# A change to a kernel

A Trainium2 kernel in raw Bass. Each change is traced through the code before it is run; then its result is given, and at the end why.

## The inputs

From the reference program:

~~~python
D_MODEL = 1024
BATCH = 1
SEQ = 256
DEPTH = 1
CHUNK = 64
EPS = 1e-6
A_HEADS = 8
A_DK = 128
A_DV = 128
A_QK = A_HEADS * A_DK
A_V = A_HEADS * A_DV
CONV_W = 4
CONV_CH = 2 * A_QK + A_V
B_HEADS = 8
B_DK = 128
B_DV = 128
B_K = B_HEADS * B_DK
B_V = B_HEADS * B_DV
IN_SPLITS = (A_QK, A_QK, A_V, A_HEADS, A_HEADS, A_V, B_K, B_V, B_K, B_V, D_MODEL, D_MODEL)
IN_WIDTH = 3 * A_QK + 2 * A_V + 2 * A_HEADS + 2 * B_K + 2 * B_V + 2 * D_MODEL
N_KEYS = 128
N_EXPERTS = N_KEYS * N_KEYS
P_HEADS = 8
P_DKEY = 256
P_DHALF = P_DKEY // 2
P_TOPK = 16
P_TOKEN_BLOCK = 128
DEPTH_2 = 2
N_MIXERS = 2
N_POOL_LAYERS = (DEPTH_2 + 1) // 2
N_ATTN_LAYERS = DEPTH_2 // 2
ALPHA = (2.0 * DEPTH_2) ** 0.25
BETA = (8.0 * DEPTH_2) ** -0.25
LN_EPS = 1e-5
POOL_WINDOWS = (2, 4, 8, 16)
N_GROUPS = len(POOL_WINDOWS)
GROUP_W = D_MODEL // N_GROUPS
HEAD_DIM = 64
N_HEADS = D_MODEL // (2 * HEAD_DIM)
V_DIM = 2 * HEAD_DIM
D_ATTN = N_HEADS * V_DIM
Q_BLOCK = 128
NUM_BUCKETS = 32
def setup_inputs(seed=0):
    out = dict(first_inputs(seed))
    for name, value in second_inputs(seed + 1).items():
        if name != "x":
            out[name + "_2"] = value
    return out
def setup_inputs(seed=0):
    import zlib
    import numpy as np
    out = dict(_drawn_inputs(seed))
    spreads = {}
    factors = {'a_onorm': 3.794,
     'b_lower_bound': 4.545,
     'b_onorm': 3.921,
     'final_norm': 2.739,
     'pool_scale_2': 8.0,
     'subln_g_2': 8.0}
    for name, (base, spread) in spreads.items():
        noise = np.random.default_rng([zlib.crc32(name.encode()), seed]).standard_normal(out[name].shape)
        drawn = base * np.exp(spread * noise) if base else spread * noise
        out[name] = jnp.asarray(drawn.astype(out[name].dtype))
    for name, factor in factors.items():
        out[name] = (out[name] * factor).astype(out[name].dtype)
    return out
~~~

## The kernel

This version passes the check below. Parts that the changes do not touch are left out, as marked.

~~~python
from contextlib import ExitStack
import numpy as np
import concourse.bass as bass
from concourse import mybir
F32 = mybir.dt.float32
I32 = mybir.dt.int32
U32 = mybir.dt.uint32
ALU = mybir.AluOpType
ACT = mybir.ActivationFunctionType
AX_X = mybir.AxisListType.X
P = 128
D = 1024
T = 256
TILES = T // P
# ... lines 15 to 51 left out
PLAN += WEIGHTS[[x for x, _ in WEIGHTS].index("ff0"):]
# ... lines 53 to 88 left out
    m = np.stack(groups, 1).astype(np.float32)
    return np.ascontiguousarray(m.reshape(TILES, P, len(WINDOWS), T).transpose(1, 0, 2, 3))
def rel_bucket(n):
    large = 16 + (np.log(np.maximum(n, 1) / 16) / np.log(8.0) * 16).astype(np.int64)
    return np.where(n < 16, n, np.minimum(large, 31))
PARTS = 10
GATE_A, Q_A, K_A, V_A, F_B, I_B, Q_B, GATE_B, MIX_A, MIX_B = range(PARTS)
SCRATCH = TILES * PARTS * D
STATE_A, STATE_B, KEPT_IN = 12, 13, 14
KEPT = SCRATCH + D * KEPT_IN
NORM_G, NORM_B = SCRATCH + 10 * D, SCRATCH + 11 * D
LOW_0, LOW_1 = KEPT, SCRATCH + D * STATE_B
POOL_AT = SCRATCH
H2, DIAGS = MIX_A, MIX_B
A_LOG, IOTA = 256, 720
ONCE = ("bt_done", "bt", "zeros", "exp_a", "z_abs", "ln", "beta", "low_diff", "q_dec", "kb", "k_dec", "q_dec_b", "k_dec_b", "low", "lam_sums", "lam_exp")
PER_TILE = {"squares": 2, "norm_root": 2, "unit_rows": 2, "N_l": LEVELS, "both": 2 * LEVELS, "sum_read": 2, "p": 2 * HEADS,
            "best_less_max": 5, "gate_exp": 5, "experts_named": 5, "gates_made": 5}
class Signal:
    def __init__(self, ctx, nc, name):
        self.sem = ctx.enter_context(nc.semaphore(name))
        self.base = 0
    def count(self, n):
        return self.sem, self.base + n
class Chain:
    def __init__(self, ctx, nc, name):
        self.sem = ctx.enter_context(nc.semaphore(name))
        self.n, self.turn = 0, 0
    def next(self):
        self.n += 1
        return self.sem
    def made(self, behind=0):
        return self.sem, self.turn + (self.n - behind)
# ... lines 122 to 143 left out
class Core:
    def __init__(self, nc, ctx, dram):
# ... lines 146 to 153 left out
        self.small = self.sb("small", [P, 768])
# ... lines 155 to 169 left out
        self.x_loaded = sig("x_loaded")
# ... lines 171 to 186 left out
        self.dve_chain = Chain(ctx, nc, "dve_chain")
# ... lines 188 to 191 left out
    def next(self, name):
        if name not in self.named:
            self.named[name] = Signal(self.ctx, self.nc, name)
        self.raised[name] = self.raised.get(name, 0) + 1
        return self.named[name].sem
    def count(self, name, n=1):
        if name not in self.named:
            self.named[name] = Signal(self.ctx, self.nc, name)
        return self.named[name].count(n)
# ... lines 201 to 204 left out
    def up(self, name):
        self.risen[name] = self.risen.get(name, 0) + 1
        return self.flag(name)
    def at(self, name, m=0, n=1):
        return self.flag(name), PER_TILE.get(name, 1) * m + n
# ... lines 210 to 217 left out
        for at, row in ((NORM_G, f"ln_{name[:-1]}_g{name[-1]}"), (NORM_B, f"ln_{name[:-1]}_b{name[-1]}")):
# ... lines 219 to 236 left out
        at = WALL_AT[first:first + max(n, 0)]
# ... lines 238 to 383 left out
def read_turned_tile(c, act, dst, nth):
    for n in (0, 2):
        act.wait_ge(*c.turned.count(2 * nth + n // 2 + 1))
# ... lines 387 to 391 left out
def read_turned(c, eng, dst, nth):
    for n in range(4):
        eng.wait_ge(*c.turned.count(4 * nth + n + 1))
# ... lines 395 to 399 left out
def rms_norm(c, first=False):
    nc = c.nc
    g, squared = c.area(NORM_G, D), c.area(10 * D, TILES, D)
    out = c.area(6 * D, TILES, D) if first else c.x
    row_in = c.ahead_loaded.base
    stat = c.small[:, 0:16]
    squares, variance, root, scale = (stat[:, 2 * n:2 * n + 2] for n in range(4))
    loads = 16 * 4 if first else 0
    with nc.Block() as block:
        @block.sync
        def _(sp):
            if first:
                for m in range(TILES):
                    sp.dma_start(c.x[:, m, :], c.dram["x"][m]).then_inc(c.x_loaded.sem, 16)
                sp.dma_start(g, c.dram["norm1"]).then_inc(c.loaded.sem, 16)
                sp.dma_start(c.mat("ident"), c.dram["mats"][:, MAT["ident"], :]).then_inc(c.loaded.sem, 16)
                sp.dma_start(c.w_conv[:, :, :], c.dram["w_conv"]).then_inc(c.loaded.sem, 16)
                sp.dma_start(c.w_bt[:, :, :], c.dram["w_bt"]).then_inc(c.loaded.sem, 16)
                for n in range(2):
                    sp.dma_start(c.panels[:, n, :], c.dram["wall"][n]).then_inc(c.panel_loaded[n].sem, 16)
            else:
                for dst, src in ((c.area(POOL_AT, TILES * len(WINDOWS), T),
                                  c.dram["pool_m"].rearrange("p m g t -> p (m g) t")),
                                 (c.area(POOL_AT + 8 * T, 2 * len(WINDOWS), 2 * P),
                                  c.dram["pool_w"].rearrange("p g k n -> p (g k) n")),
                                 (c.area(POOL_AT + 8 * T + 16 * P, D), c.dram["rows"][ROW["pool_scale"]])):
                    sp.dma_start(dst, src).then_inc(c.pool_loaded.sem, 16)
        @block.scalar
        def _(act):
            if first:
                for n in range(4):
                    act.sem_inc(c.bank_read[n].sem, 1)
# ... lines 432 to 451 stand in the diff
                dve.wait_ge(c.ahead_loaded.sem, row_in)
# ... lines 453 to 458 stand in the diff
                pe.wait_ge(*c.loaded.count(loads))
                for m in range(TILES):
                    pe.wait_ge(*c.count("normed", m + 1))
                turn(c, pe, out)
    c.loaded.base += loads
    if first:
        c.turned.base += 4
    c.end_stage()
class Project:
    def __init__(self, c):
        self.raw = c.area(SCRATCH, 3 * HEADS, T + 4)
        self.main = c.main[:, 0:SCRATCH].rearrange("p (m n t) -> p m n t", m=TILES, t=P)
        self.bt = c.ps[:, 4, 0:32]
def project_sync(c, sp):
    for dst, src in ((c.mats[:, 1:, :], c.dram["mats"][:, 1:, :]), (c.masks[:, :, :], c.dram["masks"]),
                     (c.onorm[:, :, :], c.dram["onorms"]), (c.small[:, A_LOG:A_LOG + 8], c.dram["a_log"]),
                     (c.small[:, A_LOG + 8:A_LOG + 16], c.dram["dt_bias"]),
                     (c.small[:, IOTA:IOTA + TOPK], c.dram["iota"]),
# ... lines 477 to 480 left out
def project_tensor(c, pe):
# ... lines 482 to 488 left out
    pe.wait_ge(*c.consts_loaded.count(16 * 8))
def project_scalar(c, act):
    t = Project(c)
    act.wait_ge(*c.at("zeros"))
    def silu(n):
        act.wait_ge(*c.at("conv", 0, n + 1))
        x = t.main[:, :, HEADS * (Q_A + n):HEADS * (Q_A + n + 1), :]
        act.activation(x, x, ACT.Silu).then_inc(c.act_chain.next(), 1)
# ... lines 497 to 511 left out
    act.wait_ge(*c.act_chain.made())
    act.wait_ge(*c.consts_loaded.count(16 * 8))
def project_vector(c, dve):
    t = Project(c)
    dve.memset(t.raw[:, :, 0:3], 0.0).then_inc(c.up("zeros"), 1)
    for q in range(COUNT["conv"]):
        for j in range(2):
# ... lines 519 to 521 left out
            for tap in range(CONV_W):
                for k in range(2):
# ... lines 524 to 528 left out
                    else:
                        dve.wait_ge(*c.dve_chain.made(behind=1))
                        ins = dve.scalar_tensor_tensor(out=out, in0=src, scalar=w, in1=out,
                                                       op0=ALU.mult, op1=ALU.add)
                    ins.then_inc(c.dve_chain.next(), 1)
        if q % 2:
            dve.wait_ge(*c.dve_chain.made())
            dve.memset(c.small[:, 700:701], 0.0).then_inc(c.up("conv"), 1)
    dve.wait_ge(*c.consts_loaded.count(16 * 8))
    dve.wait_ge(*c.at("bt"))
class Units:
    def __init__(self, c, names):
        self.c, self.names = c, list(names)
        self.at = {x: i for i, x in enumerate(self.names)}
# ... lines 543 to 549 left out
    def emptied(self, name):
        assert self.names[self.n] == name, (name, self.names[self.n])
        u = self.at[name]
        return self.c.pair_read[u % 2].count(u // 2)
# ... lines 554 to 556 left out
    def full(self, name):
        u = self.at[name]
        return self.c.pair_full[u % 2].count(u // 2 + 1)
    def freed(self, name):
        return self.c.pair_read[self.at[name] % 2].sem
    def read_out(self, name):
        u = self.at[name]
        return self.c.pair_read[u % 2].count(u // 2 + 1)
    def close(self):
        n = len(self.names)
        assert self.n == n, (self.n, n)
        for p in range(2):
            self.c.pair_full[p].base += (n + 1 - p) // 2
# ... lines 570 to 577 stand in the diff
        dve.wait_ge(*c.dve_chain.made())
    dve.wait_ge(*c.at(f"{of}_squares", m))
    step(dve.tensor_reduce(stat[:, 0:8], squared, AX_X, ALU.add))
    dve.tensor_scalar(stat[:, 8:16], stat[:, 0:8], 1.0 / DH, EPS, ALU.mult, ALU.add)\
       .then_inc(c.up(f"{of}_mean"), 1)
# ... lines 583 to 589 stand in the diff
DIAG_RING = 8
BEHIND = 3
UV = 2 * D
PANELS_FROM = 12
PANELS_UNTIL = 56
PARTS_FROM = 76
CHOICE_FREE = 40
DELTA_FREE = 6
GROUPS = ((0, 1), (1, 1), (2, 2), (4, 2), (6, 2))
CHOICE_PANELS, CHOICE_SCORES = {1: (1,), 2: (2, 3)}, {1: 2, 2: 3, 3: 4}
GROUP_AT = {first * TOPK: g for g, (first, _) in enumerate(GROUPS)}
class Experts:
# ... lines 602 to 628 left out
        self.buf_of, self.before, self.turn = [], [], []
# ... lines 630 to 676 left out
    def dot(self, dve, r):
# ... lines 678 to 680 left out
        dve.scalar_tensor_tensor(out=u, in0=u, scalar=1.0, in1=self.c.row(m, H2), op0=ALU.mult, op1=ALU.mult,
                                 accum_out=self.dots_at[:, m, q:q + 1]).then_inc(self.dotted, 1)
# ... lines 683 to 705 left out
    def weigh(self, act, first):
# ... lines 707 to 711 left out
        for k in range(GROUP):
            act.activation(self.weights[:, m, q + k:q + k + 1], self.gates[:, m, q + k:q + k + 1], ACT.Copy,
                           scale=self.dots_at[:, m, q + k:q + k + 1]).then_inc(self.weight_made, 1)
        for k in range(GROUP):
# ... lines 716 to 721 left out
            act.activation(self.diags[self.of_pe(r) % DIAG_RING], self.c.mat("ident"), ACT.Copy,
                           scale=self.weights[:, m, q + k:q + k + 1]).then_inc(self.diag_made, 1)
# ... lines 724 to 740 left out
def finish_vector(c, dve):
    rows = c.experts
    for m in range(TILES):
# ... lines 744 to 746 left out
        dve.tensor_tensor(x, x, rows.y(m), ALU.add).then_inc(c.dve_chain.next(), 1)
        dve.wait_ge(rows.summed, rows.of_pe(end))
        dve.wait_ge(*c.dve_chain.made())
# ... lines 750 to 766 left out
class Delta:
    def __init__(self, c, m):
        slot = lambda n: c.area(SCRATCH + D * n, HEADS, P)
        self.gate, self.qT, self.kT, self.vT = (c.part(m, a) for a in (GATE_A, Q_A, K_A, V_A))
        self.k_t, self.g_run, self.decay, self.N, self.a_qk, self.X, self.Y, self.PX, self.N_l = (
            slot(n) for n in range(9))
        self.squares, self.roots = (self.N, self.a_qk), (self.X, self.Y)
        self.b_diag, self.kb, self.wT, self.o = self.N_l, self.g_run, self.decay, self.X
        self.v_t = self.v_new = self.vT
        self.u = self.X if m else self.v_new
        self.q_dec, self.e_cols, self.k_dec = self.qT, self.PX, self.k_t
        self.S = slot(STATE_A)
        sm = c.small
        self.beta, self.z, self.z_abs, self.lnp, self.g = (
            sm[:, 16 * n:16 * n + 16].rearrange("p (m h) -> p m h", m=TILES) for n in range(5))
        self.neg_a, self.a_log, self.dt_bias = sm[:, 80:88], c.small[:, A_LOG:A_LOG + 8], c.small[:, A_LOG + 8:A_LOG + 16]
        self.e_g, self.bg = sm[:, 96:112], sm[:, 160:168]
        self.stat = sm[:, 176 + 32 * m:208 + 32 * m]
        self.un = lambda name: f"delta{m}.{name}"
def delta_scalar(c, m, act):
    t, un = Delta(c, m), c.un
# ... lines 788 to 791 left out
    for x, out in zip((t.kT, t.qT), t.squares):
        act.activation(out, x, ACT.Square).then_inc(c.up("squares"), 1)
    if m == 0:
# ... lines 795 to 797 left out
        act.activation(t.lnp, t.z_abs, ACT.Exp, scale=-1.0).then_inc(c.act_chain.next(), 1)
        act.wait_ge(*c.act_chain.made())
        act.activation(t.lnp, t.lnp, ACT.Ln, bias=1.0).then_inc(c.up("ln"), 1)
# ... lines 801 to 803 left out
    for n, x in enumerate(("norm_k", "norm_q")):
        act.wait_ge(*un.read_out(name(x)))
        act.activation(t.roots[n], t.roots[n], ACT.Exp, scale=-0.5).then_inc(c.up("norm_root"), 1)
# ... lines 807 to 845 left out
    gated_norm_scalar(c, act, "delta", m, t.o, t.stat, t.N)
    yield "gate"
def delta_vector(c, m, dve):
    t, un = Delta(c, m), c.un
    name = t.un
    bt = c.bt[:, :].rearrange("p (m n) -> p m n", m=TILES)
    def step(ins):
        ins.then_inc(c.dve_chain.next(), 1)
        dve.wait_ge(*c.dve_chain.made())
    if m == 0:
# ... lines 856 to 858 left out
        dve.wait_ge(*c.at("ln"))
        step(dve.scalar_tensor_tensor(out=t.g, in0=t.z, scalar=0.0, in1=t.lnp, op0=ALU.max, op1=ALU.add))
        dve.wait_ge(*c.at("exp_a"))
        step(dve.scalar_tensor_tensor(out=t.g, in0=t.g, scalar=-1.0, in1=spread(t.neg_a, TILES),
                                      op0=ALU.mult, op1=ALU.mult))
    dve.tensor_tensor(t.g_run, spread(c.mat("upto"), HEADS), along(t.g[:, m, :], P),
                      ALU.mult).then_inc(c.up("g_run"), 1)
    for n, (x, scale) in enumerate(((t.kT, 1.0), (t.qT, DH ** -0.5))):
        dve.wait_ge(*c.at("norm_root", m, n + 1))
        dve.scalar_tensor_tensor(out=x, in0=x, scalar=scale, in1=t.roots[n], op0=ALU.mult, op1=ALU.mult)\
# ... lines 869 to 935 left out
    gated_norm_vector(c, dve, "delta", m, t.o, t.gate, 0, t.stat, t.N)
    yield "gate"
def delta_tensor(c, m, pe):
    t, un = Delta(c, m), c.un
    name = t.un
    ones, ident, after = c.mat("ones"), c.mat("ident"), c.mat("after")
# ... lines 942 to 961 left out
    for n, x in enumerate(("norm_k", "norm_q")):
        pe.wait_ge(*c.at("squares", m, n + 1))
        wide(x, ones, t.squares[n])
# ... lines 965 to 1037 left out
class Hgrn:
    def __init__(self, c, m):
        self.gate, self.f, self.v, self.qT = (c.part(m, a) for a in (GATE_B, F_B, I_B, Q_B))
        slot = lambda n: c.area(SCRATCH + D * n, HEADS, P)
        if m == 0:
            slots = [slot(9), slot(10), slot(11)] + [c.part(0, a) for a in (Q_A, K_A, V_A)]
        else:
            slots = [slot(n) for n in range(6)]
        self.both, self.a_qk, self.log_f, self.k_t, self.kT, self.span = slots
        self.lb, self.lb1 = c.part(1, I_B), c.part(1, Q_B)
        self.e_b, self.q_dec, self.k_dec, self.o, self.squared = (
            self.span, self.both, self.kT, self.log_f, self.a_qk)
        self.S = slot(STATE_B)
        self.stat = c.small[:, 304 + 32 * m:336 + 32 * m]
        self.un = lambda name: f"hgrn{m}.{name}"
def hgrn_scalar(c, m, act):
    t, un = Hgrn(c, m), c.un
# ... lines 1055 to 1061 left out
    act.activation(t.k_t, t.f, ACT.Copy, scale=-1.0, bias=1.0).then_inc(c.up("k_b"), 1)
# ... lines 1063 to 1092 left out
    gated_norm_scalar(c, act, "hgrn", m, t.o, t.stat, t.squared)
    yield "gate"
def hgrn_vector(c, m, dve):
    t, un = Hgrn(c, m), c.un
    name = t.un
    def step(ins):
        ins.then_inc(c.dve_chain.next(), 1)
        dve.wait_ge(*c.dve_chain.made())
# ... lines 1101 to 1143 left out
    gated_norm_vector(c, dve, "hgrn", m, t.o, t.gate, 1, t.stat, t.squared)
    yield "gate"
def hgrn_tensor(c, m, pe):
    t, un = Hgrn(c, m), c.un
# ... lines 1148 to 1201 left out
class Tile:
    def __init__(self, c, m):
        base = SCRATCH if m else 0
        slot = lambda n, *shape: c.area(base + D * n, *shape)
        self.o_a, self.o_b, self.g_a, self.g_b = (c.row(m, a) for a in (GATE_A, GATE_B, MIX_A, MIX_B))
        self.aT, self.bT, self.mixT = (slot(n, KC, P) for n in (1, 2, 3))
        self.norm_row, self.squared = slot(4, D), slot(5, D)
        self.h2, self.x = c.row(m, H2), c.x[:, m, :]
        self.h2T = c.xT[:, :, m * P:(m + 1) * P]
        self.stat = c.small[:, 400 + 4 * m:404 + 4 * m]
        at = lambda n, *shape: c.area(base + 512 * n, *shape)
        self.qT = [at(n, 4, P) for n in (0, 1)]
        self.scores = [at(n, 4, N_KEYS) for n in (2, 3)]
        self.keys = slot(2, 2 * P_HEADS, N_KEYS)
        self.left, self.cand = at(8, 4, N_KEYS), at(9, 2, TOPK * TOPK)
        self.cand_left, self.hot = at(10, 2, TOPK * TOPK), at(8, 2, TOPK, TOPK)
        tops = base + 512 * 11
        self.top, self.best = c.area(tops, 4, TOPK), c.area(tops + 128, 2, TOPK)
        self.top_at, self.best_at = c.area(tops + 64, 4, TOPK), c.area(tops + 160, 2, TOPK)
        self.half_at = [c.area(tops + 192 + 32 * n, 2, TOPK) for n in range(2)]
        self.named = [c.area(tops + 256 + 32 * n, 2, TOPK) for n in range(2)]
        self.top_key = c.area(tops + 320, 4, TOPK)
        self.iota, self.total = c.small[:, IOTA:IOTA + TOPK], c.small[:, 408 + 8 * m:416 + 8 * m]
        self.experts = c.area(KEPT, TILES, SLOTS)[:, m]
        self.gates = c.area(KEPT + 256, TILES, P_HEADS, TOPK)[:, m]
        self.first = FIRST[f"branch_a.{m}"]
        self.names = [f"{x}.{m}" for x in ("branch_a", "branch_b", "w_out")]
        self.pq = f"w_pq.{m}"
        self.un = lambda name: f"choose{m}.{name}"
    def scores_of(self, g):
        first, n = GROUPS[g]
        return self.scores[first // 2 % 2][:, 2 * (first % 2):2 * (first % 2) + 2 * n, :]
def tile_tensor(c, m, pe):
    t, un = Tile(c, m), c.un
# ... lines 1236 to 1278 left out
    def score(g):
        x = t.un(f"scores{g}")
        if g == 0:
            pe.wait_ge(*c.keys_loaded.count(16 * (m + 1)))
# ... lines 1283 to 1309 left out
def tile_scalar(c, m, act):
    t, un = Tile(c, m), c.un
    if m:
        act.wait_ge(*c.at("hgrn_done", m))
    yield "turn_a"
    if m == 0:
        act.wait_ge(*c.at("hgrn_done", m))
    read_turned_tile(c, act, t.aT, 4 * m)
    yield "turn_b"
    read_turned_tile(c, act, t.bT, 4 * m + 1)
    yield "a"
    yield "b"
    read_turned_tile(c, act, t.mixT, 4 * m + 2)
    yield "mix"
    yield "out"
# ... lines 1325 to 1332 stand in the diff
        bank = 2 * ((FIRST[t.pq] + j) % 2)
        if half == 0:
            act.wait_ge(*c.at("first_head", m))
        else:
            act.wait_ge(c.panel_done.sem, FIRST[t.pq] + j + 1)
        if j >= 2:
            act.wait_ge(*un.full(t.un(f"scores{j - 1}")))
        ks = slice(0, 4) if half is None else slice(2 * half, 2 * half + 2)
        act.activation(t.qT[j % 2][:, ks, :], c.ps[:, bank, :].rearrange("p (k t) -> p k t", k=4)[:, ks, :],
                       ACT.Copy).then_inc(c.bank_read[bank].sem, 1)
    def score(g):
# ... lines 1344 to 1369 left out
def tile_vector(c, m, dve):
    t, un, chain = Tile(c, m), c.un, c.dve_chain
    def step(ins):
        ins.then_inc(chain.next(), 1)
        dve.wait_ge(*chain.made())
# ... lines 1375 to 1384 left out
    for b in (0, 2):
        dve.wait_ge(c.bank_read[b].sem, c.uses_at[f"mix.{m}"][b])
    dve.tensor_tensor(t.g_a, t.g_a, t.g_b, ALU.add).then_inc(c.up("mix"), 1)
    yield "b"
    yield "mix"
    for q in range(2):
        dve.wait_ge(c.panel_done.sem, t.first + 4 + q + 1)
        bank = 2 * ((t.first + q) % 2)
        at = c.x[:, m, q * HALF:(q + 1) * HALF]
        dve.tensor_tensor(at, at, c.ps[:, bank, :], ALU.add).then_inc(c.bank_read[bank].sem, 1)
    yield "out"
# ... lines 1396 to 1402 stand in the diff
    yield "norm"
    for stop in ("pq0a", "scores0", "pq0b", "scores1"):
        yield stop
    def top16(values, left, top, at, groups):
        at = at.bitcast(U32)
        for g in range(groups):
            dve.max(top[:, g, 0:8], values[:, g, :]).then_inc(chain.next(), 1)
        dve.wait_ge(*chain.made())
        for g in range(groups):
            dve.match_replace(left[:, g, :], top[:, g, 0:8], values[:, g, :], LOWEST).then_inc(chain.next(), 1)
            dve.max_index(at[:, g, 0:8], top[:, g, 0:8], values[:, g, :]).then_inc(chain.next(), 1)
        dve.wait_ge(*chain.made())
        for g in range(groups):
            dve.max(top[:, g, 8:16], left[:, g, :]).then_inc(chain.next(), 1)
        dve.wait_ge(*chain.made())
        for g in range(groups):
            dve.max_index(at[:, g, 8:16], top[:, g, 8:16], left[:, g, :]).then_inc(chain.next(), 1)
        dve.wait_ge(*chain.made())
    pairs_of = t.top.rearrange("p (h s) k -> p h s k", s=2)
    keys_of = t.top_key.rearrange("p (h s) k -> p h s k", s=2)
    for g, (first, n) in enumerate(GROUPS):
# ... lines 1424 to 1442 left out
        dve.tensor_scalar(halves[0], where, 4, None, ALU.logical_shift_right).then_inc(chain.next(), 1)
        dve.tensor_scalar(halves[1], where, TOPK - 1, None, ALU.bitwise_and).then_inc(chain.next(), 1)
        step(dve.tensor_copy(t.top_key[:, 0:2 * n], top_at.bitcast(U32)))
        for x, half in zip(half_at, halves):
            dve.tensor_copy(x, half).then_inc(chain.next(), 1)
        dve.wait_ge(*chain.made())
# ... lines 1449 to 1455 left out
        step(dve.scalar_tensor_tensor(out=named[0], in0=named[0], scalar=float(N_KEYS), in1=named[1],
                                      op0=ALU.mult, op1=ALU.add))
# ... lines 1458 to 1461 left out
        step(dve.reciprocal(total, total))
# ... lines 1463 to 1473 left out
def mixers_sync(c, sp):
    for m in range(TILES):
        t = Tile(c, m)
# ... lines 1477 to 1490 left out
def mixers_order():
    order, slots = [], [0]
    def part(of, *stops):
        for stop in stops:
            order.append((of, stop))
# ... lines 1496 to 1501 left out
    def panel(m, n=1):
        for _ in range(n):
            at = next(beside[m])
# ... lines 1505 to 1527 left out
    at = next(beside[0])
# ... lines 1529 to 1669 left out
    for stop in ("rms", "pooled", "mixed", "ln", "turn"):
# ... lines 1671 to 1675 left out
def units_in(order):
    units = []
    for of, stop in order:
        m = int(of[-1]) if of[-1].isdigit() else 0
        table = {"delta": delta_units(m), "hgrn": hgrn_units(m), "tile": CHOOSE_UNITS}.get(of[:-1], {})
        units += [f"{'choose' if of.startswith('tile') else of[:-1]}{of[-1]}.{x}" for x in table.get(stop, [])]
# ... lines 1682 to 1688 left out
def walk(order, programs):
    for of, stop in order:
        if of in programs:
            for reached in programs[of]:
                if reached == stop:
                    break
            else:
                raise AssertionError((of, stop))
def mixers(c, out):
# ... lines 1698 to 1700 left out
    with nc.Block() as block:
        @block.tensor
        def _(pe):
            programs = {"rows": c.experts.tensor(pe), "pool0": pool_tensor(c, 0, pe)}
            for m in range(TILES):
                programs.update({f"delta{m}": delta_tensor(c, m, pe), f"hgrn{m}": hgrn_tensor(c, m, pe),
                                 f"tile{m}": tile_tensor(c, m, pe), f"beside{m}": beside_tensor(c, m, pe)})
            project_tensor(c, pe)
            walk(order, programs)
            second_tensor(c, pe)
        @block.sync
        def _(sp):
            project_sync(c, sp)
            mixers_sync(c, sp)
# ... lines 1715 to 1721 stand in the diff
            for m in range(TILES):
                programs.update({f"delta{m}": delta_scalar(c, m, act), f"hgrn{m}": hgrn_scalar(c, m, act),
                                 f"tile{m}": tile_scalar(c, m, act), f"read{m}": beside_scalar(c, m, act)})
            project_scalar(c, act)
            walk(order, programs)
            second_scalar(c, act)
        @block.vector
        def _(dve):
            programs = {"rows": c.experts.vector(dve), "finish": finish_vector(c, dve),
                        "pool0": pool_vector(c, 0, dve)}
            for m in range(TILES):
                programs.update({f"delta{m}": delta_vector(c, m, dve), f"hgrn{m}": hgrn_vector(c, m, dve),
                                 f"tile{m}": tile_vector(c, m, dve)})
            project_vector(c, dve)
            walk(order, programs)
            second_vector(c, dve)
# ... lines 1738 to 1741 left out
class Second:
    def __init__(self, c, m):
        slot = lambda n, *shape: c.area(D * n, *(shape or (D,)))
        self.x = c.x[:, m, :]
        self.xT = c.xT[:, :, m * P:(m + 1) * P]
        self.final_row = slot(10)
        self.mats = [slot(17, len(WINDOWS), T), slot(19)[:, 0:512].rearrange("p (g t) -> p g t", g=len(WINDOWS))]
        self.pool_w = slot(32, 2 * len(WINDOWS), 2 * P)
        self.pool_scale = slot(20)
        self.normed = slot(23) if m == 0 else self.x
        self.first = slot(23)
        self.pooled = slot(24 if m == 0 else 13, KC, P)
        self.mixed = slot(25 if m == 0 else 14)
        self.centred, self.squared = (slot(8), slot(24)) if m == 0 else (slot(15), slot(14))
        self.rows = [(slot(a), slot(a + 1)) for a in (21, 11, 21, 11)]
        self.stat = c.small[:, 440 + 16 * m:456 + 16 * m]
        self.banks = c.ps[:, 4 + 2 * m:6 + 2 * m, :].rearrange("p b n -> p (b n)")
        self.sums = c.row_sums[:, m, :]
def pool_scalar(c, m, act):
# ... lines 1761 to 1768 stand in the diff
                   ACT.Copy).then_inc(c.up("pooled_read"), 1)
    yield "pooled"
    yield "mixed"
    yield from norm_scalar(c, 0, m, act)
def pool_vector(c, m, dve):
    t = Second(c, m)
    def step(ins):
        ins.then_inc(c.dve_chain.next(), 1)
        dve.wait_ge(*c.dve_chain.made())
# ... lines 1778 to 1784 stand in the diff
    yield "rms"
    yield "pooled"
    dve.wait_ge(c.pool_loaded.sem, 16 * 4)
    dve.wait_ge(*c.at("mixed", m))
    step(dve.tensor_tensor(t.mixed, c.ps[:, 6:8, :].rearrange("p b n -> p (b n)"), t.pool_scale, ALU.mult))
    step(dve.scalar_tensor_tensor(out=t.x, in0=t.normed, scalar=ALPHA, in1=t.mixed,
                                  op0=ALU.mult, op1=ALU.add, accum_out=t.sums[:, 0:1]))
    yield "mixed"
    yield from norm_vector(c, 0, m, dve)
def pool_tensor(c, m, pe):
    t = Second(c, m)
# ... lines 1796 to 1808 left out
    yield "pooled"
    pe.wait_ge(*c.at("pooled_read", m))
    for g in range(len(WINDOWS)):
        for k in range(2):
            mm = pe.matmul(c.ps[:, 6 + g // 2, (g % 2) * T:(g % 2 + 1) * T],
                           t.pooled[:, 2 * g + k, :], t.pool_w[:, 2 * g + k, :], start=(k == 0), stop=(k == 1))
    mm.then_inc(c.up("mixed"), 1)
    yield "mixed"
    yield from norm_tensor(c, 0, m, pe)
def norm_scalar(c, idx, m, act):
    t, n = Second(c, m), 2 * idx + m
# ... lines 1820 to 1827 stand in the diff
        act.activation(t.xT, t.banks.rearrange("p (k t) -> p k t", k=KC), ACT.Copy).then_inc(c.up("xT_read"), 1)
    yield "turn"
def norm_vector(c, idx, m, dve, parts=1):
    t, n = Second(c, m), 2 * idx + m
    neg_mean, squares, variance, root, scale = (t.stat[:, k:k + 1] for k in range(4, 9))
    g, b = t.rows[idx]
    if parts == 2:
        dve.tensor_tensor(t.sums[:, 0:1], t.sums[:, 0:1], t.sums[:, 1:2], ALU.add).then_inc(c.dve_chain.next(), 1)
        dve.wait_ge(*c.dve_chain.made())
    dve.tensor_scalar(neg_mean, t.sums[:, 0:1], -1.0 / D, None, ALU.mult).then_inc(c.up("ln_mean"), 1)
    dve.wait_ge(*c.at("ln_mean", n))
    dve.wait_ge(c.ln_rows_loaded.sem, 32 * (idx + 1))
    dve.scalar_tensor_tensor(out=t.centred, in0=t.x, scalar=neg_mean, in1=g,
                             op0=ALU.add, op1=ALU.mult).then_inc(c.dve_chain.next(), 1)
# ... lines 1842 to 1849 stand in the diff
    yield "turn"
def norm_tensor(c, idx, m, pe):
    t, n = Second(c, m), 2 * idx + m
    yield "ln"
    if idx < 3:
        pe.wait_ge(*c.at("ln_done", n))
        for k in range(KC):
            mm = pe.transpose(t.banks[:, k * P:(k + 1) * P], t.x[:, k * P:(k + 1) * P], c.mat("ident"))
        mm.then_inc(c.up("x_turned"), 1)
    yield "turn"
def all_of(program):
    for _ in program:
# ... lines 1862 to 1916 left out
        self.one, self.total, self.with_five, self.with_seven = (parts[:, n] for n in range(4))
        self.up = c.area(D * 15, 2, TILES, P)
# ... lines 1919 to 1964 left out
def combine_x(c, i, dve):
    t = Seven(c, 0)
    (a11, a12), (a21, a22) = t.xT
    def step(ins):
        ins.then_inc(c.dve_chain.next(), 1)
        dve.wait_ge(*c.dve_chain.made())
# ... lines 1971 to 1987 left out
def seven_vector(c, i, q, dve):
# ... lines 1989 to 1992 left out
    def step(ins):
        ins.then_inc(c.dve_chain.next(), 1)
        dve.wait_ge(*c.dve_chain.made())
    dve.wait_ge(c.one_kept.sem, u + 1)
    dve.tensor_tensor(t.gate[:, :, 0, :], p[2], t.one, ALU.add).then_inc(c.dve_chain.next(), 1)
    dve.wait_ge(c.six_done.sem, u + 1)
    step(dve.tensor_tensor(t.total, p[6], t.one, ALU.add))
    dve.tensor_tensor(t.with_seven, p[7], t.total, ALU.add).then_inc(c.dve_chain.next(), 1)
# ... lines 2001 to 2009 left out
    up, down = f"ff{i}", f"down{i}"
# ... lines 2011 to 2053 left out
    up, uses = f"ff{i}", c.uses_at[f"ff{i}"]
# ... lines 2055 to 2061 left out
def feed_vector(c, i, dve):
    up, down, uses = f"ff{i}", f"down{i}", c.uses_at[f"ff{i}"]
# ... lines 2064 to 2078 left out
    for m in range(TILES):
        t = Second(c, m)
# ... lines 2081 to 2084 left out
        dve.scalar_tensor_tensor(out=t.x, in0=t.x, scalar=ALPHA, in1=t.banks, op0=ALU.mult, op1=ALU.add,
                                 accum_out=t.sums[:, 0:1]).then_inc(c.dve_chain.next(), 1)
        dve.wait_ge(*c.dve_chain.made())
        all_of(norm_vector(c, 2 * i + 1, m, dve))
ATTENTION_UNITS = ["s0.0", "s0.1", "s1.0", "s1.1", "s1.2", "s1.3", "a0.0", "o0", "a1.0", "a1.1", "o1", "t0", "t1"]
class Attention:
    def __init__(self, c):
        slot = lambda n, *shape: c.area(D * n, *shape)
        self.qkT, self.v = slot(0, 2 * HEADS, T), slot(4, TILES, HEADS, DH)
        self.aT, self.o = slot(6, HEADS * TILES, P), slot(17, TILES, HEADS, DH)
        self.squared = slot(9, HEADS, DH)
        self.bias = slot(26, HEADS, T)
        self.s = [slot(28, 2 * HEADS, P), slot(30, 2 * HEADS, T)]
        at = D * 25
        self.lam_p, self.unseen = c.area(at, 4, HEAD_DIM), c.area(at + 256, P)
        self.lam_prod = c.area(at + 384, 2, HEAD_DIM)
        sm = c.small
        self.lam = sm[:, 32:36]
        self.stat = [sm[:, 64:96], sm[:, 144:176]]
        self.top, self.total = ([sm[:, at + 16 * m:at + 16 * m + 16] for m in range(TILES)] for at in (0, 96))
        self.un = lambda name: f"attention.{name}"
def attention_tensor(c, pe):
    t, un = Attention(c), c.un
# ... lines 2108 to 2165 left out
def attention_scalar(c, act):
    t, un = Attention(c), c.un
# ... lines 2168 to 2177 left out
    for m in range(TILES):
        act.wait_ge(*c.at("neg_top", m))
        for k in range(2 * HEADS):
            act.activation(t.s[m][:, k, :], t.s[m][:, k, :], ACT.Exp, bias=t.top[m][:, k:k + 1],
                           accum_out=t.total[m][:, k:k + 1]).then_inc(c.up("p"), 1)
        for j in range(2):
            bank = wait_product(c, act, "v", m, j)
            act.activation(flat(t.v[:, j, 4 * m:4 * m + 4, :]), c.ps[:, bank, :], ACT.Copy)\
               .then_inc(c.bank_read[bank].sem, 1)
    for m in range(TILES):
        for kt in range(m + 1):
            x = name(f"a{m}.{kt}")
            act.wait_ge(*un.full(x))
            act.activation(t.aT[:, kt * HEADS:(kt + 1) * HEADS, :], un.view(x), ACT.Copy).then_inc(un.freed(x), 1)
        x = name(f"o{m}")
        act.wait_ge(*un.full(x))
# ... lines 2194 to 2201 stand in the diff
        act.activation(c.xT[:, :, m * P:(m + 1) * P], un.view(x), ACT.Copy).then_inc(un.freed(x), 1)
def attention_vector(c, dve):
    t, un = Attention(c), c.un
    name = t.un
    def step(ins):
        ins.then_inc(c.dve_chain.next(), 1)
        dve.wait_ge(*c.dve_chain.made())
    dve.wait_ge(c.bias_loaded.sem, 48)
    step(dve.tensor_tensor(t.bias[:, :, P:T], t.bias[:, :, P:T], spread(t.unseen, HEADS), ALU.add))
    g = c.onorm[:, 2, :]
    step(dve.tensor_scalar(g, g, 1.0 - LAMBDA_INIT, None, ALU.mult))
# ... lines 2213 to 2234 left out
    for m in range(TILES):
        dve.wait_ge(*c.at("p", m, 2 * HEADS))
        step(dve.reciprocal(t.total[m], t.total[m]))
        second = t.total[m].rearrange("p (h s) -> p h s", s=2)[:, :, 1]
        step(dve.tensor_scalar(second, second, t.lam[:, 0:1], None, ALU.mult))
        step(dve.tensor_tensor(t.s[m], t.s[m], along(t.total[m], P * (m + 1)), ALU.mult))
        by_head = t.s[m].rearrange("p (h s) k -> p h s k", s=2)
        dve.tensor_tensor(by_head[:, :, 0, :], by_head[:, :, 0, :], by_head[:, :, 1, :],
                          ALU.add).then_inc(c.up("a"), 1)
    for m in range(TILES):
        stat, o = t.stat[m], t.o[:, m]
        dve.wait_ge(*c.at("o_sq", m))
        step(dve.tensor_reduce(stat[:, 0:8], t.squared, AX_X, ALU.add))
# ... lines 2248 to 2254 stand in the diff
            bank = wait_product(c, dve, "w_o", q, m)
            at = c.x[:, m, q * HALF:(q + 1) * HALF]
            dve.scalar_tensor_tensor(out=at, in0=at, scalar=ALPHA, in1=c.ps[:, bank, :], op0=ALU.mult,
                                     op1=ALU.add, accum_out=c.row_sums[:, m, q:q + 1])\
               .then_inc(c.bank_read[bank].sem, 1)
        for q in range(COUNT["w_o"]):
# ... lines 2261 to 2266 stand in the diff
    pe.wait_ge(*c.at("xT_read", 0))
    pool = pool_tensor(c, 1, pe)
    walk([("pool1", "mixed")], {"pool1": pool})
    products_by_tile(c, pe, "ff0", (0, 1), 0, True)
    all_of(pool)
    pe.wait_ge(*c.at("xT_read", 1))
    products_by_tile(c, pe, "ff0", (0, 1), 1, True)
    feed_tensor(c, 0, pe)
    all_of(norm_tensor(c, 1, 0, pe))
    attention_tensor(c, pe)
    c.uses_at["w_o"] = list(c.bank_uses)
# ... lines 2278 to 2301 left out
def second_early_sync(c, sp):
    t = Second(c, 0)
# ... lines 2304 to 2312 left out
def ln_rows_sync(c, sp, idx):
    name = LN_ROWS[idx]
    if idx >= 2:
        sp.wait_ge(*c.at("ln_done", 2 * (idx - 2) + 1))
    for dst, kind in zip(Second(c, 0).rows[idx], "gb"):
        sp.dma_start(dst, c.dram["rows"][ROW[f"ln_{name[:-1]}_{kind}{name[-1]}"]])\
          .then_inc(c.ln_rows_loaded.sem, 16)
def second_sync(c, sp, out):
    rows, t = c.experts, Attention(c)
# ... lines 2322 to 2341 left out
    sp.wait_ge(*c.stored.count(16 * TILES))
# ... lines 2343 to 2354 left out
    at = np.cumsum([0, D, D, D, HEADS, HEADS, D, D, D, D, D, D, D])
# ... lines 2356 to 2359 left out
        gate, up, down = (a[n][i] for n in ("w_gate_2", "w_up_2", "w_down_2"))
# ... lines 2361 to 2410 left out
~~~

## The check

Each version is built for the chip and then run in the instruction-level simulator with its race detector on. The run must end, and the outputs must be finite and agree with the reference within bounds. A version can fail by a data race, a semaphore race, a deadlock, NaN or inf, wrong values, a read of memory that it has not written, or a refusal by the build. The simulator fills memory that was never written with NaN and refuses most reads of bytes that still belong to an earlier tile.

## Change 1, to the kernel above

~~~diff
--- before.py
+++ after.py
@@ -432,20 +432,20 @@
                 for n in range(2):
                     act.sem_inc(c.pair_read[n].sem, 1)
                 act.wait_ge(*c.x_loaded.count(16 * TILES))
-            for m in range(TILES):
-                act.activation(squared[:, m, :], c.x[:, m, :], ACT.Square,
-                               accum_out=squares[:, m:m + 1]).then_inc(c.next("square"), 1)
-            act.wait_ge(*c.count("variance"))
-            act.activation(root, variance, ACT.Sqrt).then_inc(c.next("root"), 1)
+            act.activation(squared[:, 0, :], c.x[:, 0, :], ACT.Square,
+                           accum_out=squares[:, 0:1]).then_inc(c.next("square"), 1)
             if first:
                 read_turned(c, act, c.xT, 0)
         @block.vector
         def _(dve):
-            dve.wait_ge(*c.count("square", TILES))
+            dve.wait_ge(*c.x_loaded.count(16 * TILES))
+            dve.scalar_tensor_tensor(out=squared[:, 1, :], in0=c.x[:, 1, :], scalar=1.0, in1=c.x[:, 1, :],
+                                     op0=ALU.mult, op1=ALU.mult, accum_out=squares[:, 1:2])\
+               .then_inc(c.dve_chain.next(), 1)
+            dve.wait_ge(*c.dve_chain.made())
+            dve.wait_ge(*c.count("square"))
             dve.tensor_scalar(variance, squares, 1.0 / D, EPS, ALU.mult, ALU.add).then_inc(c.next("variance"), 1)
-            dve.wait_ge(*c.count("root"))
-            dve.reciprocal(scale, root).then_inc(c.dve_chain.next(), 1)
-            dve.wait_ge(*c.dve_chain.made())
+            dve.wait_ge(*c.count("scale"))
             if first:
                 dve.wait_ge(*c.loaded.count(loads))
             else:
@@ -453,6 +453,10 @@
             for m in range(TILES):
                 dve.scalar_tensor_tensor(out=out[:, m, :], in0=c.x[:, m, :], scalar=scale[:, m:m + 1],
                                          in1=g, op0=ALU.mult, op1=ALU.mult).then_inc(c.next("normed"), 1)
+        @block.gpsimd
+        def _(pool):
+            pool.wait_ge(*c.count("variance"))
+            pool.tensor_scalar(scale, variance, -0.5, None, ALU.pow).then_inc(c.next("scale"), 1)
         @block.tensor
         def _(pe):
             if first:
@@ -570,8 +574,9 @@
             self.c.pair_read[p].base += (n + 1 - p) // 2
 def gated_norm_scalar(c, act, of, m, o, stat, squared):
     act.activation(squared, o, ACT.Square).then_inc(c.up(f"{of}_squares"), 1)
-    act.wait_ge(*c.at(f"{of}_mean", m))
-    act.activation(stat[:, 16:24], stat[:, 8:16], ACT.Sqrt).then_inc(c.up(f"{of}_root"), 1)
+    if m:
+        act.wait_ge(*c.at(f"{of}_mean", m))
+        act.activation(stat[:, 16:24], stat[:, 8:16], ACT.Sqrt).then_inc(c.up(f"{of}_root"), 1)
 def gated_norm_vector(c, dve, of, m, o, gate, which, stat, squared):
     def step(ins):
         ins.then_inc(c.dve_chain.next(), 1)
@@ -583,7 +588,8 @@
     step(dve.tensor_tensor(o, o, spread(c.onorm[:, which, :], HEADS), ALU.mult))
     step(dve.tensor_tensor(gate, gate, o, ALU.mult))
     dve.wait_ge(*c.at(f"{of}_root", m))
-    step(dve.reciprocal(stat[:, 24:32], stat[:, 16:24]))
+    if m:
+        step(dve.reciprocal(stat[:, 24:32], stat[:, 16:24]))
     dve.tensor_tensor(gate, gate, along(stat[:, 24:32], DH), ALU.mult).then_inc(c.up(f"{of}_done"), 1)
 GROUP = 2
 ADD_EVERY = 4
@@ -1325,8 +1331,9 @@
     for b in (0, 2):
         act.wait_ge(c.bank_read[b].sem, c.uses_at[f"out.{m}"][b])
     act.activation(t.squared, t.x, ACT.Square, accum_out=t.stat[:, 0:1]).then_inc(c.up("x_squares"), 1)
-    act.wait_ge(*c.at("x_mean", m))
-    act.activation(t.stat[:, 2:3], t.stat[:, 1:2], ACT.Sqrt).then_inc(c.up("x_root"), 1)
+    if m:
+        act.wait_ge(*c.at("x_mean", m))
+        act.activation(t.stat[:, 2:3], t.stat[:, 1:2], ACT.Sqrt).then_inc(c.up("x_root"), 1)
     read_turned_tile(c, act, t.h2T, 4 * m + 3)
     yield "norm"
     def project(j, half=None):
@@ -1396,7 +1403,8 @@
     dve.wait_ge(*c.at("x_squares", m))
     dve.tensor_scalar(t.stat[:, 1:2], t.stat[:, 0:1], 1.0 / D, EPS, ALU.mult, ALU.add).then_inc(c.up("x_mean"), 1)
     dve.wait_ge(*c.at("x_root", m))
-    step(dve.reciprocal(t.stat[:, 3:4], t.stat[:, 2:3]))
+    if m:
+        step(dve.reciprocal(t.stat[:, 3:4], t.stat[:, 2:3]))
     dve.wait_ge(*c.norm_row_loaded.count(16 * (m + 1)))
     dve.scalar_tensor_tensor(out=t.h2, in0=t.x, scalar=t.stat[:, 3:4], in1=t.norm_row,
                              op0=ALU.mult, op1=ALU.mult).then_inc(c.up("h2"), 1)
@@ -1715,7 +1723,9 @@
             second_sync(c, sp, out)
         @block.gpsimd
         def _(pool):
+            early_roots_gpsimd(c, pool)
             c.experts.gpsimd(pool)
+            second_gpsimd(c, pool)
         @block.scalar
         def _(act):
             programs = {"rows": c.experts.scalar(act), "pool0": pool_scalar(c, 0, act)}
@@ -1761,8 +1771,9 @@
     t = Second(c, m)
     act.wait_ge(*c.at("sum_read", m, 2))
     act.activation(t.mixed, t.x, ACT.Square, accum_out=t.stat[:, 0:1]).then_inc(c.up("y_squares"), 1)
-    act.wait_ge(*c.at("y_mean", m))
-    act.activation(t.stat[:, 2:3], t.stat[:, 1:2], ACT.Sqrt).then_inc(c.up("y_root"), 1)
+    if m == 0:
+        act.wait_ge(*c.at("y_mean", m))
+        act.activation(t.stat[:, 2:3], t.stat[:, 1:2], ACT.Sqrt).then_inc(c.up("y_root"), 1)
     yield "rms"
     act.wait_ge(*c.at("pooled", m))
     act.activation(t.pooled.rearrange("p k t -> p (k t)"), c.ps[:, 4:6, :].rearrange("p b n -> p (b n)"),
@@ -1778,7 +1789,8 @@
     dve.wait_ge(*c.at("y_squares", m))
     dve.tensor_scalar(t.stat[:, 1:2], t.stat[:, 0:1], 1.0 / D, EPS, ALU.mult, ALU.add).then_inc(c.up("y_mean"), 1)
     dve.wait_ge(*c.at("y_root", m))
-    step(dve.reciprocal(t.stat[:, 3:4], t.stat[:, 2:3]))
+    if m == 0:
+        step(dve.reciprocal(t.stat[:, 3:4], t.stat[:, 2:3]))
     dve.wait_ge(c.final_loaded.sem, 16)
     dve.scalar_tensor_tensor(out=t.normed, in0=t.x, scalar=t.stat[:, 3:4], in1=t.final_row,
                              op0=ALU.mult, op1=ALU.mult).then_inc(c.up("y_normed"), 1)
@@ -1820,8 +1832,9 @@
     neg_mean, squares, variance, root = (t.stat[:, k:k + 1] for k in range(4, 8))
     act.wait_ge(*c.at("ln_mean", n))
     act.activation(t.squared, t.x, ACT.Square, bias=neg_mean, accum_out=squares).then_inc(c.up("ln_squares"), 1)
-    act.wait_ge(*c.at("ln_variance", n))
-    act.activation(root, variance, ACT.Sqrt).then_inc(c.up("ln_root"), 1)
+    if n == 0:
+        act.wait_ge(*c.at("ln_variance", n))
+        act.activation(root, variance, ACT.Sqrt).then_inc(c.up("ln_root"), 1)
     yield "ln"
     if idx < 3:
         act.wait_ge(*c.at("x_turned", n))
@@ -1842,8 +1855,9 @@
     dve.wait_ge(*c.at("ln_squares", n))
     dve.tensor_scalar(variance, squares, 1.0 / D, LN_EPS, ALU.mult, ALU.add).then_inc(c.up("ln_variance"), 1)
     dve.wait_ge(*c.at("ln_root", n))
-    dve.reciprocal(scale, root).then_inc(c.dve_chain.next(), 1)
-    dve.wait_ge(*c.dve_chain.made())
+    if n == 0:
+        dve.reciprocal(scale, root).then_inc(c.dve_chain.next(), 1)
+        dve.wait_ge(*c.dve_chain.made())
     dve.scalar_tensor_tensor(out=t.x, in0=t.centred, scalar=scale, in1=b,
                              op0=ALU.mult, op1=ALU.add).then_inc(c.up("ln_done"), 1)
     yield "ln"
@@ -2194,8 +2208,6 @@
         act.activation(t.o[:, m], un.view(x), ACT.Copy).then_inc(un.freed(x), 1)
         act.wait_ge(*un.read_out(x))
         act.activation(t.squared, t.o[:, m], ACT.Square).then_inc(c.up("o_sq"), 1)
-        act.wait_ge(*c.at("o_mean", m))
-        act.activation(t.stat[m][:, 16:24], t.stat[m][:, 8:16], ACT.Sqrt).then_inc(c.up("o_root"), 1)
     for m in range(TILES):
         x = name(f"t{m}")
         act.wait_ge(*un.full(x))
@@ -2248,7 +2260,6 @@
         dve.tensor_scalar(stat[:, 8:16], stat[:, 0:8], 1.0 / DH, LN_EPS, ALU.mult, ALU.add).then_inc(c.up("o_mean"), 1)
         step(dve.tensor_tensor(o, o, spread(g, HEADS), ALU.mult))
         dve.wait_ge(*c.at("o_root", m))
-        step(dve.reciprocal(stat[:, 24:32], stat[:, 16:24]))
         dve.tensor_tensor(o, o, along(stat[:, 24:32], DH), ALU.mult).then_inc(c.up("o_normed"), 1)
     for m in range(TILES):
         for q in range(COUNT["w_o"]):
@@ -2261,6 +2272,33 @@
             bank = 2 * ((FIRST["w_o"] + q) % 2) + m
             dve.wait_ge(c.bank_read[bank].sem, c.uses_at["w_o"][bank])
         all_of(norm_vector(c, 2, m, dve, parts=2))
+def early_roots_gpsimd(c, pool):
+    for of, t in (("delta", Delta(c, 0)), ("hgrn", Hgrn(c, 0))):
+        pool.wait_ge(*c.at(f"{of}_mean"))
+        pool.tensor_scalar(t.stat[:, 24:32], t.stat[:, 8:16], -0.5, None, ALU.pow).then_inc(c.up(f"{of}_root"), 1)
+    t = Tile(c, 0)
+    pool.wait_ge(*c.at("x_mean"))
+    pool.tensor_scalar(t.stat[:, 3:4], t.stat[:, 1:2], -0.5, None, ALU.pow).then_inc(c.up("x_root"), 1)
+def second_gpsimd(c, pool):
+    def ln(idx, m):
+        stat = Second(c, m).stat
+        pool.wait_ge(*c.at("ln_variance", 2 * idx + m))
+        pool.tensor_scalar(stat[:, 8:9], stat[:, 6:7], -0.5, None, ALU.pow).then_inc(c.up("ln_root"), 1)
+    stat = Second(c, 1).stat
+    pool.wait_ge(*c.at("y_mean", 1))
+    pool.wait_ge(*c.at("y_root", 0))
+    pool.tensor_scalar(stat[:, 3:4], stat[:, 1:2], -0.5, None, ALU.pow).then_inc(c.up("y_root"), 1)
+    pool.wait_ge(*c.at("ln_root", 0))
+    ln(0, 1)
+    for m in range(TILES):
+        ln(1, m)
+    for m in range(TILES):
+        stat = Attention(c).stat[m]
+        pool.wait_ge(*c.at("o_mean", m))
+        pool.tensor_scalar(stat[:, 24:32], stat[:, 8:16], -0.5, None, ALU.pow).then_inc(c.up("o_root"), 1)
+    for idx in (2, 3):
+        for m in range(TILES):
+            ln(idx, m)
 def second_tensor(c, pe):
     pe.wait_ge(*c.at("sum_read", 1, 2))
     c.uses_at["ff0"] = list(c.bank_uses)
~~~

### Trace

1. Hunks in order.
 - `rms_norm` (432, 453): ACT squares tile 0 only; DVE squares tile 1 with `accum_out=squares[:, 1:2]`; a new GpSimd block writes `scale` from `variance`; signal `root` gives way to `scale`.
 - `gated_norm_scalar` / `gated_norm_vector` (570, 583): for m = 0 the ACT wait on `{of}_mean`, the Sqrt and the DVE reciprocal go.
 - `tile_scalar` / `tile_vector` (1325, 1396): the same for `x_mean`, `x_root`, m = 0.
 - `mixers` (1715): GpSimd runs `early_roots_gpsimd`, the experts, then `second_gpsimd`.
 - `pool_scalar` / `pool_vector` (1761, 1778): ACT and DVE keep the root only for m = 0.
 - `norm_scalar` / `norm_vector` (1820, 1842): kept only for n = 0.
 - `attention_scalar` / `attention_vector` (2194, 2248): the wait on `o_mean`, the Sqrt and the reciprocal go for both m.
 - New functions (2261): GpSimd `pow` with -0.5 into the stat columns that the reciprocal filled.

2. `rms_norm`. Can DVE use `squares` before both columns exist? Column 0 comes from ACT with `square` += 1, met by `dve.wait_ge(*c.count("square"))`. Column 1 comes from DVE itself, followed by `dve.wait_ge(*c.dve_chain.made())`. The Trainium skill says that a same-engine Vector read after write needs a semaphore, and this wait supplies it. The DVE read of `c.x[:, 1, :]` is preceded by `x_loaded.count(16 * TILES)` = base + 32. `squared[:, 0]` and `squared[:, 1]` are disjoint rows. Both columns are written before `variance` is formed.

3. The GpSimd operand in `rms_norm`. `variance` is columns 2:4 and `scale` columns 6:8 of `c.small`, both SBUF, so the engine's lack of a PSUM port does not matter. Pool waits `variance`, writes two columns, raises `scale`; DVE waits `scale` before `scalar=scale[:, m:m + 1]`. The input is a mean of squares plus 1e-6, so it is positive and pow(-0.5) is finite. Whether GpSimd accepts `ALU.pow`, the Trainium skill does not say; this remains a small build risk.

4. Mixed incrementers. Could tile 1's wait be met early, since `delta_root` is raised by Pool for m = 0 and by ACT for m = 1? ACT's raise follows `act.wait_ge(*c.at("delta_mean", 1))`, that is 2. DVE raises `delta_mean` the second time only after its tile 0 code passed `dve.wait_ge(*c.at("delta_root", 0))`, that is 1, provided that DVE walks tile 0's gate first. So Pool's raise precedes ACT's. `hgrn_root` and `x_root` have the same form. Value 1 means Pool and value 2 means ACT.

5. Pool order. `early_roots_gpsimd` waits `delta_mean` 1, `hgrn_mean` 1, `x_mean` 1. Could DVE reach hgrn0's gate first and wait for a root that Pool has not reached? That is decided by `mixers_order`, whose lines are left out. `x_mean` comes after both gates, since the tile uses both branches. The experts' gathers follow the tile's choice and so follow its norm; `c.experts.gpsimd` starting later costs nothing visible.

6. Second half on Pool. Raises by `ln_root`: n = 0 by ACT (1), n = 1 by Pool (2) after `pool.wait_ge(*c.at("ln_root", 0))`; then 2 and 3, attention's `o_root` 1 and 2, then 4 to 7. DVE's order is pool norms, `feed_vector(0)`, attention with its idx 2 norms, then idx 3. These agree. `y_root` value 2 is raised after `pool.wait_ge(*c.at("y_root", 0))`. Stat columns: in `Second`, root is column 7 and scale column 8, and Pool writes `stat[:, 8:9]` from `stat[:, 6:7]`, which is `variance`. Indices match.

7. Removed ACT waits outside `rms_norm`, one at a time: did any also protect a buffer?
 - `x_mean`, m = 0: `t.squared` is read by nobody in the printed code (the accumulator is used), and the ACT path then reads turned h2, which follows DVE's `h2`.
 - `y_mean`, m = 1: the Square writes `t.mixed` with the result in `accum_out`. ACT then waits `pooled`.
 - `ln_variance`, n ≥ 1: `t.squared` is again a discarded product, and for idx < 3 ACT then waits `x_turned`, which follows DVE's `ln_done` and so its wait on `ln_squares`; at idx 3 the two tiles' squares go to different slots.
 - `{of}_mean`, m = 0: here the square itself is data, reduced by DVE. For delta, `t.N` is `slot(3)` for both tiles, and ACT's `delta_scalar(1)` writes `t.squares` there. The lines before that write, 788 to 791, are left out, so this stays open.
 - `o_mean`, both m: again the square itself is data. Step 8 follows it.

8. Attention. `self.squared = slot(9, HEADS, DH)` is one buffer with no index m. ACT writes it on each trip: `act.activation(t.squared, t.o[:, m], ACT.Square).then_inc(c.up("o_sq"), 1)`. DVE reads it on each trip: `dve.wait_ge(*c.at("o_sq", m))` then `dve.tensor_reduce(stat[:, 0:8], squared...)` over `t.squared`, then `o_mean` += 1. Before the change ACT waited for `o_mean` = m + 1 ahead of the Sqrt, so trip 1's Square came after trip 0's reduce. That wait is deleted.

9. Does another wait order ACT's second Square after DVE's first reduce? ACT's trip 1 waits are `un.full("attention.a1.0")`, `full("a1.1")`, `full("o1")` and `read_out("o1")`. `read_out` is raised by ACT's own copy. The `full` signals are PE's. PE's a1 units need the probabilities of tile 1, signalled by `c.up("a")` from DVE; both `a` raises stand in the DVE loop before the loop with `o_sq`. So they say nothing of the reduce. Positions in `ATTENTION_UNITS`: a0.0 = 6, o0 = 7, a1.0 = 8, a1.1 = 9, o1 = 10; the pair slots that PE reuses for a1.0, a1.1 and o1 are released by ACT copies with `un.freed(x)`. Lines 2108 to 2165 of `attention_tensor` are left out, but the product o1 needs `aT` and `v`, both made by ACT, and nothing that DVE makes after `o_sq`. `t0` needs `o_normed`, but ACT reads it in the later loop.

10. Concrete schedule. ACT raises `o_sq` to 1. DVE starts the reduce of 8 × 128 values per partition. ACT meanwhile copies a1.0, a1.1 and o1 as PE fills them and writes `t.squared` for m = 1. The engines are independent; the Trainium skill states that unsynchronised access to the same memory by two engines is a real hazard. No chain leads from the reduce to the second Square, whatever the timing. It is a write after read with no ordering. If DVE were late it would also give tile 0 the sums of tile 1.

11. The rest of attention. Pool writes `stat[:, 24:32]` after `o_mean` m + 1, and DVE waits `o_root` before `along(stat[:, 24:32], DH)`. The in-place `o` product with `g` is stepped before it. Stats for m = 0 and 1 are columns 64:96 and 144:176, disjoint. No second fault is found here.

12. Weighing. The certain finding is the single `t.squared` in attention, whose only guard was the removed `o_mean` wait. A like fault on `t.N` between delta tiles is possible earlier, and would be the same kind. Pool's order against `mixers_order` and the legality of `pow` remain unseen and are less likely. Forecast: the race detector stops the version on an unordered ACT write against a DVE read of the squares.

Verdict before the run: it fails with a data race (chance of passing: 6 in 100).

### Result

The version was refused by the build.

~~~text
AssertionError: tensor_scalar on nc.gpsimd: op0=pow and op1=bypass must each be one of bypass, add, subtract, mult, max, min, is_equal, is_gt, is_ge, is_le, is_lt, the Pool engine's TENSOR_SCALAR op set (neuron-cc: NCC_IXCG966 "Instruction engine check failed (Pool)"; a bit-vector op pair is a Vector-engine-only form there, NCC_IBIR766). not_equal and the bit-vector ops run on nc.vector.tensor_scalar; divide, pow, mod and abs_max on neither engine's tensor_scalar
  line 2446, in kernel: build(nc, dram, out)
  line 2385, in build: rms_norm(c, first=True)
  line 456, in rms_norm: @block.gpsimd
  line 459, in _: pool.tensor_scalar(scale, variance, -0.5, None, ALU.pow).then_inc(c.next("scale"), 1)
~~~

## Trying a fix

The refusal names `tensor_scalar` on `nc.gpsimd` with `op0=pow`, and traces it to `pool.tensor_scalar(scale, variance, -0.5, None, ALU.pow)` in `rms_norm`. The added GpSimd block set it off. The same form stands at five more places, in `early_roots_gpsimd` and `second_gpsimd`, and the message says that neither engine's `tensor_scalar` takes `pow`. A repair can give the inverse root on Pool from listed ops. A seed from the float's bits, 1597463007 less half the word, errs by about 3.5 percent, and three Newton steps with `mult` and `add` reach fp32 rounding. The idle root columns serve as workspace. Steps 8 to 10 also found the unguarded `t.squared` in attention; the second Square must wait for `o_mean` 1. Step 7 left `t.N` open, so ACT's `{of}_mean` wait returns without its root.

~~~diff
--- before.py
+++ after.py
@@ -186,4 +186,5 @@
         self.act_chain = Chain(ctx, nc, "act_chain")
         self.dve_chain = Chain(ctx, nc, "dve_chain")
+        self.pool_chain = Chain(ctx, nc, "pool_chain")
         self.w_bt = self.sb("w_bt", [P, KC, 16])
         self.w_conv = self.sb("w_conv", [P, 3 * HEADS, CONV_W])
@@ -398,4 +399,19 @@
     for n in range(4):
         pe.wait_ge(c.bank_read[n].sem, c.bank_uses[n])
+def inverse_root(c, pool, out, value, work, raised):
+    def step(ins):
+        ins.then_inc(c.pool_chain.next(), 1)
+        pool.wait_ge(*c.pool_chain.made())
+    step(pool.tensor_copy(work, value.bitcast(I32)))
+    step(pool.tensor_scalar(work, work, -0.5, 1597463007.0, ALU.mult, ALU.add))
+    step(pool.tensor_copy(out.bitcast(I32), work))
+    for n in range(3):
+        step(pool.tensor_tensor(work, out, out, ALU.mult))
+        step(pool.tensor_tensor(work, work, value, ALU.mult))
+        step(pool.tensor_scalar(work, work, -0.5, 1.5, ALU.mult, ALU.add))
+        ins = pool.tensor_tensor(out, out, work, ALU.mult)
+        if n < 2:
+            step(ins)
+    ins.then_inc(raised, 1)
 def rms_norm(c, first=False):
     nc = c.nc
@@ -457,5 +473,5 @@
         def _(pool):
             pool.wait_ge(*c.count("variance"))
-            pool.tensor_scalar(scale, variance, -0.5, None, ALU.pow).then_inc(c.next("scale"), 1)
+            inverse_root(c, pool, scale, variance, root, c.next("scale"))
         @block.tensor
         def _(pe):
@@ -575,6 +591,6 @@
 def gated_norm_scalar(c, act, of, m, o, stat, squared):
     act.activation(squared, o, ACT.Square).then_inc(c.up(f"{of}_squares"), 1)
+    act.wait_ge(*c.at(f"{of}_mean", m))
     if m:
-        act.wait_ge(*c.at(f"{of}_mean", m))
         act.activation(stat[:, 16:24], stat[:, 8:16], ACT.Sqrt).then_inc(c.up(f"{of}_root"), 1)
 def gated_norm_vector(c, dve, of, m, o, gate, which, stat, squared):
@@ -2208,4 +2224,6 @@
         act.activation(t.o[:, m], un.view(x), ACT.Copy).then_inc(un.freed(x), 1)
         act.wait_ge(*un.read_out(x))
+        if m:
+            act.wait_ge(*c.at("o_mean", m - 1))
         act.activation(t.squared, t.o[:, m], ACT.Square).then_inc(c.up("o_sq"), 1)
     for m in range(TILES):
@@ -2276,17 +2294,17 @@
     for of, t in (("delta", Delta(c, 0)), ("hgrn", Hgrn(c, 0))):
         pool.wait_ge(*c.at(f"{of}_mean"))
-        pool.tensor_scalar(t.stat[:, 24:32], t.stat[:, 8:16], -0.5, None, ALU.pow).then_inc(c.up(f"{of}_root"), 1)
+        inverse_root(c, pool, t.stat[:, 24:32], t.stat[:, 8:16], t.stat[:, 16:24], c.up(f"{of}_root"))
     t = Tile(c, 0)
     pool.wait_ge(*c.at("x_mean"))
-    pool.tensor_scalar(t.stat[:, 3:4], t.stat[:, 1:2], -0.5, None, ALU.pow).then_inc(c.up("x_root"), 1)
+    inverse_root(c, pool, t.stat[:, 3:4], t.stat[:, 1:2], t.stat[:, 2:3], c.up("x_root"))
 def second_gpsimd(c, pool):
     def ln(idx, m):
         stat = Second(c, m).stat
         pool.wait_ge(*c.at("ln_variance", 2 * idx + m))
-        pool.tensor_scalar(stat[:, 8:9], stat[:, 6:7], -0.5, None, ALU.pow).then_inc(c.up("ln_root"), 1)
+        inverse_root(c, pool, stat[:, 8:9], stat[:, 6:7], stat[:, 7:8], c.up("ln_root"))
     stat = Second(c, 1).stat
     pool.wait_ge(*c.at("y_mean", 1))
     pool.wait_ge(*c.at("y_root", 0))
-    pool.tensor_scalar(stat[:, 3:4], stat[:, 1:2], -0.5, None, ALU.pow).then_inc(c.up("y_root"), 1)
+    inverse_root(c, pool, stat[:, 3:4], stat[:, 1:2], stat[:, 2:3], c.up("y_root"))
     pool.wait_ge(*c.at("ln_root", 0))
     ln(0, 1)
@@ -2296,5 +2314,5 @@
         stat = Attention(c).stat[m]
         pool.wait_ge(*c.at("o_mean", m))
-        pool.tensor_scalar(stat[:, 24:32], stat[:, 8:16], -0.5, None, ALU.pow).then_inc(c.up("o_root"), 1)
+        inverse_root(c, pool, stat[:, 24:32], stat[:, 8:16], stat[:, 16:24], c.up("o_root"))
     for idx in (2, 3):
         for m in range(TILES):
~~~

All six `pow` calls go, and Pool uses only `mult`, `add` and converting copies, each dependent step behind its own chain wait. The attention Square waits for the first reduce, which needs nothing later from ACT, so no cycle arises. The new risks are the integer view on Pool, one more semaphore, and the order in which Pool waits for the two gates, which rests on left-out lines. Another removed ACT wait may also have guarded a buffer. Passing is somewhat more likely than not. Chance of passing: 62 in 100.

The patched version passed the check.

The run confirms that Pool accepts the integer view, the converting copies and the `mult` and `add` steps, and that the outputs stay within bounds; the patched version was not run on a chip. It cures the refusal. It gives up part of the change: ACT again waits for `{of}_mean` at m = 0, order that no run showed to be needed. The restored `{of}_mean` guard was not tested alone.

## Why change 1 failed

An op has to be in the set of the instruction on the engine that executes it, and membership in `ALU` does not give that. By the message, moving the power to the Vector engine's `tensor_scalar` would not have helped. The build checks this as each line is issued, so it stops before any order of events matters. Before the change these lines were safe because the roots that it moved were an ACT `Sqrt` followed by a DVE `reciprocal`.

On a chip. The build refuses this version, so no program exists and nothing reaches a chip.

The trace in hindsight. Step 3 went wrong. It reached the deciding line and question and then set it aside as "a small build risk". The printed sign was that `ALU.pow` stands in no printed line of the kernel before this change. Step 11 missed it again: the Pool write of `stat[:, 24:32]` that it passes is the same `tensor_scalar` with `ALU.pow`, so its "No second fault is found here" is false. Step 12 then ranked it below a race that needs a built program.

Steps 8 to 10 hold by the printed code, in which the lines of `attention_tensor` are left out: `t.squared` in `Attention` is one buffer for both tiles, and the removed ACT wait on `o_mean` was the printed guard between the Vector reduce and the next Square. The patched version makes ACT wait for `o_mean` of tile 0 before the second Square, so it does not have that fault. The race itself was not run.

On step 7's open question about delta's `t.N`: the failing version never ran, and the patched version restores the ACT wait on `{of}_mean`.

To carry over. When a change gives an engine's instruction an op that the printed kernel did not use there before, check that op against the engine's op set for that exact instruction before tracing any order; `pow` is refused in `tensor_scalar`, though the same inverse root passed when built from `mult` and `add`.
